# A change to a kernel

A Trainium2 kernel in Tile. Each change is traced through the code before it is run; then its result is given, and at the end why.

## The inputs

From the reference program:

~~~python
D_MODEL = 1024
BATCH = 1
SEQ = 1024
DEPTH = 1
MEM_LEN = 256
GLA_HEADS = 4
GLA_DK = 64
GLA_DV = 128
GLA_RANK = 16
GLA_TAU = 16.0
GLA_CHUNK = 64
GLA_QK = GLA_HEADS * GLA_DK
GLA_V = GLA_HEADS * GLA_DV
FOX_HEADS = 4
FOX_HD = 128
FOX_W = FOX_HEADS * FOX_HD
FOX_BLOCK = 128
MEM_HEADS = 4
MEM_HD = 128
MEM_W = MEM_HEADS * MEM_HD
N_BRANCH = 3
BRANCH_W = 512
D_FF = -(-8 * D_MODEL // (3 * 256)) * 256
EPS = 1e-6
IN_SIZES = (GLA_QK, GLA_QK, GLA_V, GLA_V, GLA_RANK,
            FOX_W, FOX_W, FOX_W, FOX_HEADS,
            MEM_W,
            N_BRANCH * D_MODEL)
IN_WIDTH = sum(IN_SIZES)
IN_OFFSETS = tuple(int(o) for o in np.cumsum(IN_SIZES)[:-1])
kernel_name = "hybrid_gla_fox_mem_parallel_trunk"
_drawn_inputs = setup_inputs
def setup_inputs(seed: int = 0) -> dict:
    key = jax.random.key(seed)
    ks = jax.random.split(key, 24)
    L, D = DEPTH, D_MODEL
    def nrm(k, shape, scale):
        return jax.random.normal(k, shape, jnp.float32) * scale
    def gain(k, shape):
        return 1.0 + 0.02 * jax.random.normal(k, shape, jnp.float32)
    return {
        "x": nrm(ks[0], (BATCH, SEQ, D), 1.0),
        "mem": nrm(ks[1], (BATCH, MEM_LEN, D), 1.0),
        "g_mix": gain(ks[2], (L, D)),
        "w_in": nrm(ks[3], (L, D, IN_WIDTH), D ** -0.5),
        "w_gla_a2": nrm(ks[4], (L, GLA_RANK, GLA_QK), GLA_RANK ** -0.5),
        "b_gla_a": nrm(ks[5], (L, GLA_QK), 0.1),
        "g_gla_out": gain(ks[6], (L, GLA_V)),
        "b_fox_f": nrm(ks[7], (L, FOX_HEADS), 0.1),
        "g_fox_q": gain(ks[8], (L, FOX_HD)),
        "g_fox_k": gain(ks[9], (L, FOX_HD)),
        "g_mem": gain(ks[10], (L, D)),
        "w_mem_kv": nrm(ks[11], (L, D, 2 * MEM_W), D ** -0.5),
        "g_mem_q": gain(ks[12], (L, MEM_HD)),
        "g_mem_k": gain(ks[13], (L, MEM_HD)),
        "b_gate": nrm(ks[14], (L, N_BRANCH * D), 0.1),
        "w_branch": nrm(ks[15], (L, N_BRANCH, BRANCH_W, D), BRANCH_W ** -0.5),
        "w_out": nrm(ks[16], (L, D, D), D ** -0.5),
        "g_ffn": gain(ks[17], (L, D)),
        "w_ffn_gate": nrm(ks[18], (L, D, D_FF), D ** -0.5),
        "w_ffn_up": nrm(ks[19], (L, D, D_FF), D ** -0.5),
        "w_ffn_down": nrm(ks[20], (L, D_FF, D), D_FF ** -0.5),
    }
def setup_inputs(seed=0):
    import zlib
    import numpy as np
    out = dict(_drawn_inputs(seed))
    spreads = {}
    factors = {'g_mix': 3.068,
     'b_gla_a': 3.701,
     'g_gla_out': 8.0,
     'b_fox_f': 5.207,
     'g_fox_q': 8.0,
     'g_fox_k': 8.0,
     'g_mem': 8.0,
     'g_mem_q': 8.0,
     'g_mem_k': 8.0,
     'b_gate': 3.035,
     'g_ffn': 11.713}
    for name, (base, spread) in spreads.items():
        noise = np.random.default_rng([zlib.crc32(name.encode()), seed]).standard_normal(out[name].shape)
        drawn = base * np.exp(spread * noise) if base else spread * noise
        out[name] = __import__('jax').numpy.asarray(drawn.astype(out[name].dtype))
    for name, factor in factors.items():
        out[name] = (out[name] * factor).astype(out[name].dtype)
    return out
~~~

## The kernel

This version passes the check below. Parts that the changes do not touch are left out, as marked.

~~~python
from contextlib import ExitStack
import concourse.bass as bass
import concourse.tile as tile
from concourse import mybir
F32 = mybir.dt.float32
F32R = mybir.dt.float32r
AF = mybir.ActivationFunctionType
ALU = mybir.AluOpType
PSUM = bass.MemoryType.PSUM
DRAM = bass.MemoryType.DRAM
P = 128
S = 1024
D = 1024
KT = 8
M = 256
DFF = 2816
NF = DFF // P
EPS = 1e-6
H2 = (slice(0, 512), slice(512, 1024))
NP = NF // 2
# ... lines 21 to 27 left out
class Lanes:
    def __init__(self):
        self.t, self.lanes, self.n = 0.0, [], 0
    def add(self, gen, rank, filler=False):
        self.n += 1
        self.lanes.append([(filler, rank, self.n), gen, 0.0, None])
        self.lanes.sort(key=lambda x: x[0])
    def run(self, fillers=False):
        while any(fillers or not x[0][0] for x in self.lanes):
# ... lines 37 to 39 left out
            go = [x for x in self.lanes if x[3] is None]
# ... lines 41 to 55 left out
def trunk(tc, xT, memT, wT, wmkv, wmq0, wmq1, wgv, wfox, a2, par, cst, wbr, wout, wfg, wfu, wfd, outT):
    nc = tc.nc
    root = ExitStack()
# ... lines 59 to 61 left out
    cp = pool(root, "const")
# ... lines 63 to 67 left out
    ident = cs[:, 0:P]
    tri = cs[:, P:2 * P]
    after = cs[:, 3 * P:]
    ones = cp.tile([P, P], F32, name="ones")
    mhalf = cp.tile([P, 1], F32, name="mhalf")
    rc = cp.tile([P, KT], F32, name="rc")
    def rsqrt_(out, x, n, inv):
        nc.vector.tensor_scalar(out, x, inv, EPS, ALU.mult, ALU.add)
        nc.gpsimd.tensor_tensor(out, out, mhalf.broadcast_to([P, n]), ALU.pow)
    def row_factors(ssqs, bank, rcol, rb, dg):
        ps = bank()
# ... lines 79 to 87 left out
        for sl in H2:
# ... lines 89 to 101 left out
    hl = [hp_.tile([P, S], F32R, name=f"hl{k}") for k in range(KT)]
# ... lines 103 to 107 left out
    factors = []
# ... lines 109 to 111 left out
        raw = ts_.tile([P, S], F32, tag="raw", bufs=2, name="raw")
        hi = ts_.tile([P, S], F32R, tag="whi", bufs=2, name="whi")
        lo = ts_.tile([P, S], F32R, tag="wlo", bufs=2, name="wlo")
# ... lines 115 to 118 left out
    def t_mm(ps, hi, lo, k, sl, kw=None):
        kw = k if kw is None else kw
        ks = slice(kw * P, (kw + 1) * P)
# ... lines 122 to 144 left out
        raw = tm_.tile([P, 768], F32, tag="raw", bufs=2, name="raw")
        hi = tm_.tile([P, 768], F32R, tag="whi", bufs=5, name="whi")
        lo = tm_.tile([P, 768], F32R, tag="wlo", bufs=5, name="wlo")
# ... lines 148 to 151 left out
    def strip_lane(src, evac):
        w = [tm_load(src[:, sl], 512) for sl in H2]
        pst = [bank("pm", 2), bank("pm", 2)]
# ... lines 155 to 163 left out
        for h, sl in enumerate(H2):
            evac(h, sl, pst[h])
        yield 0, LAG["strip"]
    def mem_group(src, evac):
        pst = [bank("pm", 2), bank("pm", 2)]
# ... lines 169 to 181 left out
    def group_lane(src, n, nm, evac, gate=None):
# ... lines 183 to 196 left out
        nc.scalar.activation(hi, ps, AF.Copy, scale=g)
# ... lines 198 to 213 left out
    ssq = [sp.tile([P, S], F32, name="ssq"), ts_.tile([P, S], F32, tag="gz", bufs=1, name="ssq_b")]
# ... lines 215 to 218 left out
    def w0_load(pl, src, n, *tags):
        raw, hi, lo = (pl.tile([P, n], t, tag=tag, bufs=b, name="w0") for t, tag, b in tags)
        def part(a, b, c):
            nc.sync.dma_start(raw[:, a:b], src[:, c + a:c + b])
            nc.vector.tensor_copy(hi[:, a:b], raw[:, a:b])
            nc.vector.tensor_tensor(lo[:, a:b], raw[:, a:b], hi[:, a:b].bitcast(F32), ALU.subtract)
# ... lines 225 to 229 left out
    for k in range(KT):
        xr = sp.tile([P, S], F32, tag="xr", bufs=5, name="xr")
        g = pr[:, C_GMIX + k:C_GMIX + k + 1]
        for sl in H2 if k == 0 else (slice(0, S),):
# ... lines 234 to 247 left out
        sq = sp.tile([P, S], F32, tag="sq", bufs=2, name="sq") if k > 1 else ssq[k]
# ... lines 249 to 256 left out
    z0 = [sp.tile([P, S], F32, tag="sq", bufs=2, name="z0") for j in range(2)]
    for j in range(2):
        for h, sl in enumerate(H2):
# ... lines 260 to 263 left out
        yield from row_factors(ssq[:1], lambda: bank("at", 3), rc, rbc, sp.tile([P, S], F32, tag="xr", bufs=5, name="diag"))
# ... lines 265 to 273 left out
    def mem_lane():
        for q in range(2):
# ... lines 276 to 280 left out
            sq = sp.tile([P, 4, M], F32, tag="xr", bufs=5, name="msq")
# ... lines 282 to 285 left out
        ps = bank("at", 3)
# ... lines 287 to 289 left out
        ready = []
# ... lines 291 to 318 left out
    lanes.add(gate_lane(range(2, 24)), 9, filler=True)
# ... lines 320 to 358 left out
    def cross_lane(units):
        for h, u in units:
            yield lambda: qT[h, u // 2][2] if (h, u // 2) in qT else None
            qa, qb, _ = qT[h, u // 2]
# ... lines 363 to 404 left out
        yield from group_lane(wmq1, M, KT, mq_evac(1), gate=lambda m: 0 if crossed[0] >= (3 if m < 4 else 7) else None)
# ... lines 406 to 420 left out
    at = [gp.tile([P, 512], F32, name=f"at{i}") for i in range(2)]
# ... lines 422 to 433 left out
    def gla_pair(pair):
# ... lines 435 to 437 left out
        for sl in H2:
# ... lines 439 to 442 left out
        nc.scalar.activation(e, e, AF.Exp, scale=-1.0)
# ... lines 444 to 446 left out
        for sl in H2:
            nc.vector.tensor_tensor_scan(cum[:, sl], smask, z[:, sl], 0.0, ALU.mult, ALU.add)
        last = chunks(cum)[:, :, 63:64]
# ... lines 450 to 456 left out
        gate = [gp.tile([P, S], F32, tag="gate", bufs=2, name="gate") for h in range(2)]
# ... lines 458 to 467 left out
        nc.scalar.activation(eb, eb, AF.Exp, scale=1.0 / 16)
        nc.vector.tensor_tensor(ko, kk, eb, ALU.mult)
        ec = gp.tile([P, S], F32, tag="gt", bufs=3, name="ec")
        nc.scalar.activation(ec, cum, AF.Exp, scale=-1.0 / 16)
        nc.vector.tensor_tensor(kk, kk, ec, ALU.mult)
        ea = gp.tile([P, S], F32, tag="gt", bufs=3, name="ea")
        nc.scalar.activation(ea, cum, AF.Exp, scale=1.0 / 16)
# ... lines 475 to 498 left out
        for hf in range(2):
# ... lines 500 to 547 left out
            def out_norm(hf=hf, osb=osb, oss=oss):
# ... lines 549 to 552 left out
                for h in range(2):
                    yield lambda h=h: 0 if len(gated) > h else None
                    ps = bank("at", 3)
                    for t in range(4):
                        nc.tensor.transpose(ps[:, t * P:(t + 1) * P], osb[:, h, t, :], ident)
                    gsl = gate[h][:, H2[hf]]
                    hd = pair * 2 + h
                    nc.vector.scalar_tensor_tensor(gsl, ps, gs[:, hd:hd + 1], gsl, ALU.mult, ALU.mult)
                    nc.sync.dma_start(y_d[hd][:, H2[hf]], gsl)
                    yield 430, LAG["bank"]
                ends.append(lanes.t)
            lanes.add(out_norm(), 0)
        yield lambda: 0 if len(ends) == 2 else None
    def forget_lane():
        z, e = (gp.tile([P, KT, 4], F32, name=f"lf{i}") for i in range(2))
        nc.vector.tensor_tensor(z, gf[:, :, 16:20], pr[:, C_BF:C_BF + 4].unsqueeze(1).broadcast_to([P, KT, 4]), ALU.add)
        nc.scalar.activation(e, z, AF.Abs)
        nc.scalar.activation(e, e, AF.Exp, scale=-1.0)
# ... lines 571 to 574 left out
        nc.vector.scalar_tensor_tensor(z, z, 0.0, e, ALU.min, ALU.subtract)
        nc.vector.tensor_copy(lf, z.unsqueeze(1).broadcast_to([P, 4, KT, 4]))
# ... lines 577 to 581 left out
        ps = bank("at", 3)
        nc.tensor.matmul(ps[:, :P], after, fl(lf), start=True, stop=False)
        nc.tensor.matmul(ps[:, :P], ones, fl(later), start=False, stop=True)
        rs = gp.tile([P, 2 * P], F32, name="rs")
        nc.scalar.copy(rs[:, :P], ps[:, :P])
        yield 430, 1500
        ps = bank("at", 3)
        nc.tensor.transpose(ps[:, :P], rs[:, :P], ident)
        nc.scalar.copy(rs[:, P:], ps[:, :P])
# ... lines 591 to 595 left out
    G.close()
    F = ExitStack()
    fp = pool(F, "fox", side="right")
    identr = fp.tile([P, P], F32R, name="identr")
    negr = fp.tile([P, P], F32R, name="negr")
    nc.gpsimd.tensor_copy(identr, ident)
# ... lines 602 to 604 left out
    def fox_evac(h):
        now, out = {}, qkv[h]
        def evac(m, ps):
            t = m % 4
            if t == 0:
                now["raw"] = fp.tile([P, 4, M], F32, tag="qk", bufs=2, name="qk")
                now["ss"] = fp.tile([P, 8], F32, tag="ss", bufs=2, name="ss")
                out["v"].append((fp.tile([P, 4, P], F32R, tag="vh", bufs=3, name="vh"),
# ... lines 613 to 615 left out
            nc.scalar.activation(raw[:, t, :], ps[:, :M], AF.Copy, scale=r)
# ... lines 617 to 619 left out
            if t == 3:
                def queries_keys():
                    rsqrt_(ss, ss, 8, 1.0 / P)
                    rv = raw.rearrange("p t (h c) -> p (t h) c", c=P)
                    nc.vector.tensor_tensor(rv, rv, ss.unsqueeze(2).broadcast_to([P, 8, P]), ALU.mult)
                    yield 0, LAG["fox_q"]
                    for w, (nm, g, bufs) in enumerate((("q", gs[:, 4:5], 2), ("k", pr[:, C_FK:C_FK + 1], 3))):
                        ps2 = bank("at", 3)
                        for i in range(4):
                            nc.tensor.transpose(ps2[:, i * P:(i + 1) * P], raw[:, i, w * P:(w + 1) * P], ident)
# ... lines 630 to 632 left out
                        out[nm].append((a, b, lanes.t + LAG["split"]))
# ... lines 634 to 636 left out
    def fox_proj_lane():
        for h in range(4):
            def gate(m, h=h):
                if m % 4:
                    return 0
                return 0 if done[0] >= (4 * h - 2 if m == 0 else 4 * h) else None
            yield from group_lane(wfox[h], 384, KT, fox_evac(h), gate=gate)
    def fox_lane():
        tail = None
        for h in range(4):
            for j in range(4):
# ... lines 648 to 651 left out
                nc.sync.dma_start(R[:, :W].rearrange("p (t k) -> p t k", k=P), r_d[j:j + 1, :2 * j + 2, h, :].broadcast_to([P, 2 * j + 2, P]))
                nc.gpsimd.tensor_tensor(R[:, W - P:W], R[:, W - P:W], cs[:, 2 * P:3 * P], ALU.add)
                pp = []
                for t in range(2):
# ... lines 656 to 662 left out
                    for c in range(nch):
                        n = min(512, w - c * 512)
                        ka, kb = kvq["k"][c][:2]
                        ps = bank("at", 3)
# ... lines 667 to 671 left out
                        cc = slice(c * 512, c * 512 + n)
                        nc.vector.tensor_tensor_reduce(sc[:, cc], ps[:, :n], R[:, cc], 1.0,
                                                       -3.0e38 if c == 0 else mx[:, c - 1:c], ALU.add, ALU.max, mx[:, c:c + 1])
                        yield 3 * max(n, 256) / 2.4 + 54, 0
                    nc.vector.tensor_scalar(mx[:, 2:3], mx[:, nch - 1:nch], -1.0, None, ALU.mult)
                    nc.scalar.activation(sc[:, :w], sc[:, :w], AF.Exp, bias=mx[:, 2:3], accum_out=sm)
                    nc.vector.reciprocal(sm, sm)
                    nc.vector.tensor_scalar(sc[:, :w], sc[:, :w], sm, None, ALU.mult)
                    pp.append(sc)
# ... lines 681 to 686 left out
                for kp in range(j + 2):
                    if kp <= j:
                        pt = bank("at", 3)
                        n = 512 if kp < j else 384
                        for kb in range(2):
                            for t in range(2):
                                if kp == j and kb == 1 and t == 0:
                                    continue
                                c = kb * M + t * P if n == 512 or kb == 0 else M
                                ks = (2 * kp + kb) * P
                                nc.tensor.transpose(pt[:, c:c + P], pp[t][:, ks:ks + P], ident)
                        a = fp.tile([P, 512], F32R, tag="pa", bufs=2, name="pa")
                        b = fp.tile([P, 512], F32R, tag="pb", bufs=2, name="pb")
                        nc.scalar.copy(a[:, :n], pt[:, :n])
                        nc.vector.tensor_tensor(b[:, :n], pt[:, :n], a[:, :n].bitcast(F32), ALU.subtract)
                        def pv(h=h, j=j, kp=kp, n=n, a=a, b=b, o=o, v=kvq["v"]):
                            for kb in range(2):
                                va, vb = (x[:, (2 * kp + kb) % 4, :] for x in v[(2 * kp + kb) // 4])
                                sl = slice(kb * M, min(n, kb * M + M))
# ... lines 706 to 709 left out
                            if kp == j:
                                y = fp.tile([P, M], F32, tag="y", bufs=2, name="y")
                                nc.scalar.copy(y, o)
                                nc.sync.dma_start(y_d[4 + h][:, j * M:(j + 1) * M], y)
                        wait.append((pv, lanes.t + 428 + LAG["fox_pt"]))
# ... lines 715 to 730 left out
    F.close()
    TM.close()
    lanes.run(True)
    def load_split(pl, src, n, tag, rb, hb, lb=None):
        raw = pl.tile([P, n], F32, tag=tag + "r", bufs=rb, name="raw")
        nc.sync.dma_start(raw, src)
        hi = pl.tile([P, n], F32R, tag=tag + "h", bufs=hb, name="hi")
        lo = pl.tile([P, n], F32R, tag=tag + "l", bufs=lb or hb, name="lo")
        nc.scalar.copy(hi, raw)
        nc.vector.tensor_tensor(lo, raw, hi.bitcast(F32), ALU.subtract)
        return hi, lo
    def mm3(pst, hi, lo, xs, first, last, more=False):
        for ps, (a, _) in zip(pst, xs):
            nc.tensor.matmul(ps, hi, a, start=first, stop=False, skip_group_check=more)
        for ps, (_, b) in zip(pst, xs):
            nc.tensor.matmul(ps, hi, b, start=False, stop=False, skip_group_check=more)
        for ps, (a, _) in zip(pst, xs):
# ... lines 748 to 758 stand in the diff
        raw = yp.tile([P, S], F32, tag="yr", bufs=2, name="raw")
        nc.sync.dma_start(raw, src)
        y_n[0] += 1
        if y_n[0] % 5 == 0:
            return split(fifth(), fifth(), raw)
        return split(yp.tile([P, S], F32R, tag="yh", bufs=4, name="hi"), yp.tile([P, S], F32R, tag="yl", bufs=4, name="lo"),
                     raw)
    def split(hi, lo, raw):
        nc.scalar.copy(hi, raw)
        nc.vector.tensor_tensor(lo, raw, hi.bitcast(F32), ALU.subtract)
        return hi, lo
# ... lines 770 to 783 stand in the diff
            for jj in range(4):
# ... lines 785 to 791 stand in the diff
                    for k in range(4):
                        c = (j2 * 4 + k) * P
                        mm3(pst, hi[:, c:c + P], lo[:, c:c + P], [(ys[k][0][:, s], ys[k][1][:, s]) for s in H2],
# ... lines 795 to 879 stand in the diff
            if first:
                self.at = {"A11": (*first, 0), "A12": (*first, 512)}
        def load(self):
            self.ra, self.rb = w4(), w4()
            nc.sync.dma_start(self.ra, self.src[:, 0:S])
            nc.sync.dma_start(self.rb, self.src[:, S:2 * S])
        def a(self):
# ... lines 887 to 943 stand in the diff
        banks = {}
        for i, (bk, an, bn) in enumerate(SEQ):
            first = bk not in banks
            if first:
                banks[bk] = bank8()
            ps = banks[bk]
            for k in range(nk):
                (ah, al), (bh, bl) = A(an, k), B(bn, k)
                mm3([ps], ah, al, [(bh, bl)], first and k == 0, k == nk - 1, not first)
                if k == nk - 1:
                    reads[i](ps)
                yield
    hB = lambda name, k: hops[name, k]
    class Pair:
# ... lines 958 to 963 stand in the diff
                nc.scalar.copy(t[i][l], ps)
            return read
        def plus(self, t, i, l, then):
            def read(ps):
                add(t[i][l], ps, t[i][l])
                then(i, l)
            return read
        def reads(self, t, then, last):
            return [self.keep(t, 0, 0), self.plus(t, 0, 0, then), self.keep(t, 0, 1), self.keep(t, 1, 1),
# ... lines 973 to 991 stand in the diff
            sub(t4, b21, t2)
            for i, t in enumerate((b11, b21, t2, t1, t3, b22, t4)):
                nc.gpsimd.dma_start(act_d[p][i], t)
    class Sums:
        def __init__(self, p):
            self.p, ta, tb = p, w4(), w4()
            self.t = [t[:, s] for t in (ta, tb) for s in H2]
            for o in range(4):
                nc.sync.dma_start(self.t[o].rearrange("p (j c) -> p j c", c=P),
                                  wfd[:, p, :, o, :].rearrange("j p c -> p j c"))
        def make(self):
            a11, a12, a22, a21 = self.t
            add(a22, a21, a22)
            sub(a21, a11, a21)
            sub(a11, a22, a11)
            sub(a12, a12, a11)
            for o, t in enumerate((a11, a22, a21, a12)):
                nc.gpsimd.dma_start(sum_d[self.p][:, :, o, :].rearrange("j p c -> p j c"),
                                    t.rearrange("p (j c) -> p j c", c=P))
    ORDER = ("B11", "B21", "T2", "T1", "T3", "B22", "T4")
    acc = [[None, None] for j in range(KT)]
# ... lines 1013 to 1062 stand in the diff
            ops[x] = split(hi, lo, lo.bitcast(F32))
        del raw[:k]
# ... lines 1065 to 1155 stand in the diff
                              wfd[jj, p0:p0 + n, :, 0:2, :].rearrange("n p o c -> p n o c"))
            for w in range(2):
                for q in range(n):
                    nc.sync.dma_start(self.raws[1 + w][:, q, :].rearrange("p (o c) -> p o c", c=P),
                                      sum_d[p0 + q][jj, :, 2 * w:2 * w + 2, :])
            nc.sync.dma_start(self.raws[3], wfd[jj, p0:p0 + n, :, 2, :].rearrange("n p c -> p n c"))
# ... lines 1162 to 1168 stand in the diff
                    "A22": (3, 0)}[name]
            return tuple(t[:, k, o:o + P] for t in self.hl[w])
    steps = [(b, jj, sum(DOWN[:b]), n) for b, n in enumerate(DOWN) for jj in range(4)]
    share = lambda i, n: 7 * n * (i + 1) // 11 - 7 * n * i // 11
    da = tc.manual_schedule(engines={mybir.EngineType.DVE, mybir.EngineType.Activation})
    da.__enter__()
    pairs += [Pair() for p in range(2, NP)]
    strip = [g0, u0, g1] + [Strip(w[p]) for p in range(1, NP) for w in (wfg, wfu)][1:]
    strip[3].load()
    for n in range(2, 2 * NP):
        p, up = n // 2, n % 2
        end = n == 2 * NP - 1
        q = q2 if n == 2 else pairs[p].up(strip[n].get) if up else pairs[p].gate(strip[n].get)
        nxt = None if end else strip[n + 1]
        if end:
# ... lines 1184 to 1193 stand in the diff
                sums.make()
            if i == 0 and up and p == 4:
                sums = Sums(0)
            if i == 3 and up and p == 4:
                sums.make()
            if end:
                left(name, 4)
                if i in (2, 4, 5, 6):
                    wts.part()
                if i > 1:
                    part(share(i - 2, DOWN[0]))
            else:
                if i == 2:
                    nxt.a()
                if i == 4:
                    nxt.b()
                if i == 5:
                    nxt.c_sums()
                    nxt.d()
                if i == 6:
                    nxt.c()
# ... lines 1215 to 1220 stand in the diff
        wts = Weights(*steps[s_ + 1][1:]) if s_ + 1 < len(steps) else None
        j1, j2 = jj, jj + 4
        if b == 1:
            xs = {j: w4() for j in (j1, j2)}
            for j, x in xs.items():
                for h, sl in enumerate(H2):
                    nc.sync.dma_start(x[:, sl], x_d[j][h])
        if jj == 1 and not end:
            need(p0 + n, DOWN[b + 1])
        def into(j, h, done):
            def read(ps):
                if acc[j][h] is None:
                    acc[j][h] = cell("acc")
                    nc.scalar.copy(acc[j][h], ps)
                    return
                t = acc[j][h]
                add(t, ps, t)
                if done and end:
                    nc.sync.dma_start(outT[j][:, H2[h]], t)
            return read
        q = products(w.get, lambda name, k: ops[name, p0 + k], n,
                     [into(j1, 0, False), into(j1, 0, True), into(j1, 1, False), into(j2, 1, False),
                      into(j2, 1, True), into(j1, 1, True), into(j2, 0, True)])
        for i, (_, _, name) in enumerate(SEQ):
            go(q, n)
            if jj == 0 and i < 6:
                part(share(5 + i, n))
            if jj == 3 and not end:
                left(name, n)
            if s_ == 1 and i == 1:
                pairs[NP - 1].store(NP - 1)
            if b == 1 and i in (3, 5):
                j = j1 if i == 3 else j2
                for h, sl in enumerate(H2):
                    add(acc[j][h], acc[j][h], xs[j][:, sl])
            if wts and i in (2, 4, 5, 6):
                wts.part()
            if i > 1 and jj == 3 and not end:
                part(share(i - 2, DOWN[b + 1]))
        go(q)
    da.__exit__(None, None, None)
    pe.__exit__(None, None, None)
    root.close()
def kernel(**inputs):
# ... lines 1265 to 1268 left out
    cc = np.ascontiguousarray
    def strips(w):
        k, n = w.shape[0] // P, w.shape[1] // P
        return cc(w.reshape(k, P, n, P).transpose(2, 1, 0, 3)).reshape(n, P, k * P)
    def group(w):
        return cc(w.reshape(4, 2, P, w.shape[1]).transpose(0, 2, 1, 3)).reshape(4, P, 2 * w.shape[1])
    def pairs(w):
        n = w.shape[1] // 256
        return cc(w.reshape(2, 4, P, n, 2, P).transpose(3, 2, 4, 0, 1, 5)).reshape(n, P, 2 * S)
    cols = lambda v: cc(v.reshape(-1, P).T)
# ... lines 1279 to 1282 left out
    sl = lambda v, i, n=P: v[:, i * n:(i + 1) * n]
# ... lines 1284 to 1287 left out
    cst[:, 2 * P:3 * P] = np.where(idx[None, :] > idx[:, None], -1e30, 0.0)
# ... lines 1289 to 1293 left out
    ins = {
        "xT": cc(a["x"][0].T).reshape(KT, P, S),
        "memT": cc(a["mem"][0].T.reshape(2, 4, P, M).transpose(0, 2, 1, 3)),
        "wT": np.concatenate([strips(np.concatenate([sl(gq, p), sl(gk, p), sl(gg, 2 * p), sl(gg, 2 * p + 1)], axis=1))
                              for p in range(2)] + [strips(bg)]),
        "wmkv": np.stack([group(sl(a["w_mem_kv"][0], g, M)) for g in (0, 2, 1, 3)]),
        "wmq0": group(np.concatenate([mq[:, :M], ga1, ff], axis=1)),
        "wmq1": group(mq[:, M:]),
        "wgv": np.stack([group(sl(gv, p, M)) for p in range(2)]),
        "wfox": np.stack([group(np.concatenate([sl(fq, h), sl(fk, h), sl(fv, h)], axis=1)) for h in range(4)]),
# ... lines 1304 to 1311 stand in the diff
                  .transpose(3, 1, 2, 0, 4)),
    }
    nc = bacc.Bacc("TRN2", target_bir_lowering=False, num_devices=1)
    aps = [nc.dram_tensor(f"in_{n}", v.shape, mybir.dt.from_np(v.dtype), kind="ExternalInput").ap()
           for n, v in ins.items()]
    aps.append(nc.dram_tensor("outT", (KT, P, S), F32, kind="ExternalOutput").ap())
    with tile.TileContext(nc, schedule_with_timeline_sim=True) as tc:
        trunk(tc, *aps)
    r = run_bass_kernel_spmd(nc, [{f"in_{n}": v for n, v in ins.items()}], core_ids=[0])
    return cc(r.results[0]["outT"].reshape(D, S).T).reshape(1, S, D)
~~~

## The check

Each version is built for the chip and then run in the instruction-level simulator with its race detector on. The run must end, and the outputs must be finite and agree with the reference within bounds. A version can fail by a data race, a semaphore race, a deadlock, NaN or inf, wrong values, a read of memory that it has not written, or a refusal by the build. The simulator fills memory that was never written with NaN and refuses most reads of bytes that still belong to an earlier tile. Tile gives a tile its slot at its first write; tiles of one tag take their slots in the order in which the code first writes them, while other ready work may be reordered; a deadlock over slots is found when the kernel is built. The race detector takes semaphore waits and drains, with what follows from them, as order. Queue order serves between TensorE's matmuls and transposes, except in the row-tile case below; on another engine it does not order a compute instruction's write after an earlier compute instruction's read, whatever the distance. It also counts as data races, when nothing orders them, two engines on one PSUM bank and 32-partition quadrant, reads included; two matmuls from different row tiles of one tiling mode into one bank and quadrant; and two Pool instructions in which different Q7 cores both read or both write the same 16 partitions, the cores being counted from each operand's start partition. A wait on an engine's compute instruction covers its earlier compute instructions. Most reads of SBUF or PSUM bytes last written under another tensor's name are refused, padding included.

## Change 1, to the kernel above

~~~diff
--- before.py
+++ after.py
@@ -748,11 +748,15 @@
             nc.tensor.matmul(ps, lo, a, start=False, stop=last, skip_group_check=more)
     A.close()
     ap_ = pool(root, "acc", side="right")
+    fp_ = pool(root, "factors", side="right")
+    rb = fp_.tile([P, S], F32, name="rb")
+    nc.gpsimd.memset(rb, 0.0)
     Y = ExitStack()
     wp = pool(Y, "wstage", side="right")
     load_w = lambda src: load_split(wp, src, S, "w", 2, 2)
     yp = pool(Y, "y", side="right")
     y5 = pool(Y, "y5", side="right")
+    wx = pool(Y, "w_first", side="right")
     fifth = lambda: y5.tile([P, S], F32R, tag="fifth", bufs=2, name="fifth")
     y_n = [0]
     def load_y(src):
@@ -770,14 +774,25 @@
     ps8 = pool(root, "ps8", space=PSUM)
     bank8 = lambda: ps8.tile([P, 512], F32, tag="ps", bufs=8, name="ps")
     xp = pool(root, "weights")
-    four = lambda tag, dt=F32R: xp.tile([P, S], dt, tag=tag, bufs=2, name=tag)
-    two = lambda tag, dt=F32R, name=None: xp.tile([P, 512], dt, tag=tag, bufs=2, name=name or tag)
-    cell = lambda name: ap_.tile([P, 512], F32, tag="cell", bufs=18, name=name)
-    acc = [[cell("acc") for h in range(2)] for k in range(KT)]
-    BM = ExitStack()
-    mp = pool(BM, "merged")
-    mgh = [mp.tile([P, S], F32R, name=f"mgh{k}") for k in range(KT)]
-    mgl = [mp.tile([P, S], F32R, name=f"mgl{k}") for k in range(KT)]
+    one = lambda pl, tag, dt=F32R, n=1, w=S: pl.tile([P, w], dt, tag=tag, bufs=n, name=tag)
+    a4 = lambda: (one(xp, "ah"), one(xp, "al"))
+    s2_ = lambda: (one(xp, "s2h"), one(xp, "s2l"))
+    hp1 = pool(root, "h2a")
+    hp2 = pool(root, "h2b")
+    RING = {"B11": hp1, "B21": hp1, "T2": hp2, "T1": hp2}
+    slot = lambda name: tuple(RING[name].tile([P, 512], F32R, tag=name + x, bufs=4, name=name + x) for x in "hl")
+    cell = lambda name: ap_.tile([P, 512], F32, tag="cell", bufs=16, name=name)
+    add = lambda o, a, b: nc.vector.tensor_tensor(o, a, b, ALU.add)
+    sub = lambda o, a, b: nc.vector.tensor_tensor(o, a, b, ALU.subtract)
+    mul = lambda o, a, b: nc.vector.tensor_tensor(o, a, b, ALU.mult)
+    cells = lambda name: {(j, h): cell(name) for js, h in ((range(4), 0), (range(4), 1), (range(4, 8), 1), (range(4, 8), 0))
+                          for j in js}
+    am = cells("am")
+    mg = {}
+    def half_split(name, k, raw):
+        mg[name, k] = hi, lo = slot(name)
+        nc.scalar.activation(hi, raw, AF.Copy, scale=0.5)
+        nc.vector.scalar_tensor_tensor(lo, raw, 0.5, hi.bitcast(F32), ALU.mult, ALU.subtract)
     def merge_lane():
         for n, br in enumerate((2, 0, 1)):
             ys = [load_y(y_d[br * 4 + k]) for k in range(4)]
@@ -785,7 +800,7 @@
                 tgs = [wp.tile([P, S], F32, tag="tg", bufs=2, name="tg") for j2 in range(2)]
                 hi, lo = load_w(wbr[br, jj])
                 for j2 in range(2):
-                    j = jj * 2 + j2
+                    j = jj + 4 * j2
                     tg = tgs[j2]
                     nc.sync.dma_start(tg, tg_d[br * 8 + j])
                     pst = [bank8(), bank8()]
@@ -795,85 +810,45 @@
                             k == 0, k == 3)
                     for h, s in enumerate(H2):
                         if n == 0:
-                            nc.vector.scalar_tensor_tensor(acc[j][h], tg[:, s], 1.0, pst[h], ALU.add, ALU.mult)
+                            nc.vector.scalar_tensor_tensor(am[j, h], tg[:, s], 1.0, pst[h], ALU.add, ALU.mult)
                         else:
                             nc.vector.scalar_tensor_tensor(tg[:, s], tg[:, s], 1.0, pst[h], ALU.add, ALU.mult)
-                            nc.gpsimd.tensor_tensor(acc[j][h], acc[j][h], tg[:, s], ALU.add)
-                        if n == 2:
-                            nc.scalar.activation(mgh[j][:, s], acc[j][h], AF.Copy, scale=0.5)
-                            nc.vector.scalar_tensor_tensor(mgl[j][:, s], acc[j][h], 0.5, mgh[j][:, s].bitcast(F32),
-                                                           ALU.mult, ALU.subtract)
+                            nc.gpsimd.tensor_tensor(am[j, h], am[j, h], tg[:, s], ALU.add)
+                    if n == 2 and j2 == 0:
+                        m11, m12 = am[jj, 0], am[jj, 1]
+                        half_split("B11", jj, m11)
+                        sub(m11, m12, m11)
+                        half_split("T1", jj, m11)
+                    if n == 2 and j2 == 1:
+                        m21, m22 = am[jj + 4, 0], am[jj + 4, 1]
+                        half_split("B21", jj, m21)
+                        sub(m11, m22, m11)
+                        half_split("T2", jj, m11)
+                        sub(m12, m22, m12)
+                        sub(m21, m21, m11)
     merge_lane()
-    wout0 = four("l4"), four("l4")
-    raw = wp.tile([P, S], F32, tag="wr", bufs=2, name="raw")
-    nc.sync.dma_start(raw, wout[0])
-    nc.scalar.copy(wout0[0], raw)
-    nc.vector.tensor_tensor(wout0[1], raw, wout0[0].bitcast(F32), ALU.subtract)
+    wo_a, wo_s = a4(), s2_()
+    ra = wp.tile([P, S], F32, tag="wr", bufs=2, name="raw")
+    rb_, sa = (one(wx, "wx", F32, 2) for i in range(2))
+    nc.sync.dma_start(ra, wout[0][:, 0:S])
+    nc.sync.dma_start(rb_, wout[0][:, S:2 * S])
+    split(*wo_a, ra)
+    add(sa[:, 512:], rb_[:, :512], rb_[:, 512:])
+    sub(sa[:, :512], sa[:, 512:], ra[:, :512])
+    split(*wo_s, sa)
     Y.close()
-    hp1 = pool(root, "h2a", side="right")
+    hp3 = pool(root, "h2c", side="right")
+    RING.update({n: hp3 for n in ("T3", "B22", "T4")})
+    xq = pool(root, "weights2", side="right")
+    s3_ = lambda: (one(xq, "s3h"), one(xq, "s3l"))
+    d2_ = lambda: (one(xq, "d2h", n=2, w=512), one(xq, "d2l", n=2, w=512))
     ws = pool(root, "wstage2", side="right")
-    a4 = lambda: (ws.tile([P, S], F32R, tag="ah", bufs=1, name="ah"), ws.tile([P, S], F32R, tag="al", bufs=1, name="al"))
-    w4 = lambda: ws.tile([P, S], F32, tag="w4", bufs=6, name="w4")
-    h4 = lambda: four("h4")
-    l4 = lambda: four("l4")
-    h2 = lambda: two("h2")
-    l2 = lambda: two("l2")
-    add = lambda o, a, b: nc.vector.tensor_tensor(o, a, b, ALU.add)
-    sub = lambda o, a, b: nc.vector.tensor_tensor(o, a, b, ALU.subtract)
-    mul = lambda o, a, b: nc.vector.tensor_tensor(o, a, b, ALU.mult)
+    w4 = lambda dt=F32: ws.tile([P, S], dt, tag="w4", bufs=6, name="w4")
     x_d = [[dp.tile([P, 512], F32, name=f"x_d{j}_{h}") for h in range(2)] for j in range(KT)]
     act_d = [dp.tile([7, P, 512], F32, name=f"act_d{p}") for p in range(NP)]
     sum_d = [dp.tile([4, P, 4, P], F32, name=f"sum_d{p}") for p in range(NP)]
-    x1 = [[None, None] for j in range(KT)]
     hops = {}
     gain = lambda k: pr[:, C_GFFN + k:C_GFFN + k + 1]
-    wo = {0: wout0}
-    def out_w(i):
-        if i < 2 * KT:
-            raw = w4()
-            nc.sync.dma_start(raw, wout[i % KT])
-            wo[i] = split(*(a4() if i % 3 == 1 else (h4(), l4())), raw)
-    out_w(1)
-    def out_half(h):
-        sl = H2[h]
-        ssq = two("l2", F32, "ssq")
-        for j in range(KT):
-            x1[j][h] = x = cell("x1")
-            nc.sync.dma_start(x, xT[j][:, sl])
-            out_w(h * KT + j + 2)
-            hi, lo = wo.pop(h * KT + j)
-            ps = bank8()
-            for k in range(KT):
-                ks = slice(k * P, (k + 1) * P)
-                mm3([ps], hi[:, ks], lo[:, ks], [(mgh[k][:, sl], mgl[k][:, sl])], k == 0, k == KT - 1)
-            add(x, x, ps)
-            nc.gpsimd.dma_start(x_d[j][h], x)
-            sq = two("h2", F32, "sq") if j else ssq
-            nc.scalar.activation(sq, x, AF.Square)
-            if j:
-                add(ssq, ssq, sq)
-            yield ssq
-    def half_factors(ssq):
-        rcol = cp.tile([P, 4], F32, tag="rcol", bufs=2, name="rcol")
-        dg = two("h2", F32, "dg")
-        ps = bank8()
-        for t in range(4):
-            nc.tensor.matmul(ps[:, t:t + 1], ssq[:, t * P:(t + 1) * P], ones[:, 0:1], start=True, stop=True)
-        rsqrt_(rcol, ps[:, :4], 4, 1.0 / D)
-        nc.vector.tensor_tensor(dg.rearrange("p (t c) -> p t c", c=P), ident.unsqueeze(1).broadcast_to([P, 4, P]),
-                                rcol.unsqueeze(2).broadcast_to([P, 4, P]), ALU.mult)
-        yield
-        ps = bank8()
-        nc.tensor.matmul(ps, ones, dg, start=True, stop=True)
-        yield ps
-    def hop(pl, tag, n, src):
-        return split(pl.tile([P, 512], F32R, tag=tag + "h", bufs=n, name=tag + "h"),
-                     pl.tile([P, 512], F32R, tag=tag + "l", bufs=n, name=tag + "l"), src)
-    def early(src):
-        raw = w4()
-        nc.sync.dma_start(raw, src[:, 0:S])
-        return split(ep.tile([P, S], F32R, tag="eh", bufs=2, name="eh"),
-                     ep.tile([P, S], F32R, tag="el", bufs=2, name="el"), raw)
     class Strip:
         def __init__(self, src, first=None):
             self.src, self.at = src, {}
@@ -887,57 +862,30 @@
             if not self.at:
                 h, l = split(*a4(), self.ra)
                 self.at = {"A11": (h, l, 0), "A12": (h, l, 512)}
-        def b(self, own=True):
+        def b_sums(self):
             sa, ra, rb_ = w4(), self.ra, self.rb
             self.s2, s1 = sa[:, :512], sa[:, 512:]
             add(s1, rb_[:, :512], rb_[:, 512:])
             sub(self.s2, s1, ra[:, :512])
-            h, l = split(*((h4(), l4()) if own else a4()), sa)
+            return sa
+        def b(self, own=True):
+            sa = self.b_sums()
+            h, l = split(*(s2_() if own else a4()), sa)
             self.at.update({"S2": (h, l, 0), "S1": (h, l, 512)})
         def c_sums(self):
             self.sb = w4()
             sub(self.sb[:, 512:], self.ra[:, 512:], self.s2)
             sub(self.sb[:, :512], self.ra[:, :512], self.rb[:, :512])
-        def c(self):
-            h, l = split(h4(), l4(), self.sb)
+        def c(self, own=True):
+            h, l = split(*(s3_() if own else s2_()), self.sb)
             self.at.update({"S3": (h, l, 0), "S4": (h, l, 512)})
         def d(self):
-            h, l = split(h2(), l2(), self.rb[:, 512:])
+            h, l = split(*d2_(), self.rb[:, 512:])
             self.at["A22"] = (h, l, 0)
         def get(self, name, k):
             h, l, o = self.at[name]
             o += k * P
             return h[:, o:o + P], l[:, o:o + P]
-    for ssq in out_half(0):
-        if ssq is not None and x1[1][0] is None:
-            E = ExitStack()
-            ep = pool(E, "early", side="right")
-    fac = half_factors(ssq)
-    for j, ssq in enumerate(out_half(1)):
-        if j == 0:
-            next(fac)
-        if j == 1:
-            rb = next(fac)
-        if 1 <= j <= 4:
-            for k in (2 * j - 2, 2 * j - 1):
-                x = x1[k][0]
-                nc.vector.scalar_tensor_tensor(x, x, gain(k), rb, ALU.mult, ALU.mult)
-                hops["B11" if k < 4 else "B21", k % 4] = hop(hp1, "ha", 8, x)
-        if j == 4:
-            e1 = early(wfu[0])
-        if j == 5:
-            e2 = early(wfg[1])
-        if j == 6:
-            g0 = Strip(wfg[0])
-            g0.load()
-            g0.a()
-        x = x1[j][1]
-        nc.scalar.activation(x, x, AF.Copy, scale=gain(j))
-        if j > 3:
-            sub(x, x, x1[j - 4][1])
-    fac = half_factors(ssq)
-    BM.close()
-    hp2 = pool(root, "h2b")
     SEQ = (("b", "A11", "B11"), ("a", "A12", "B21"), ("b", "S2", "T2"), ("c", "S1", "T1"), ("b", "S3", "T3"),
            ("c", "S4", "B22"), ("b", "A22", "T4"))
     def products(A, B, nk, reads):
@@ -958,6 +906,7 @@
         def __init__(self):
             self.g = [[None, None], [None, None]]
             self.u = [[None, None], [None, None]]
+            self.T = None
         def keep(self, t, i, l):
             def read(ps):
                 t[i][l] = cell("t")
@@ -973,19 +922,38 @@
                     self.plus(t, 1, 1, then), self.plus(t, 0, 1, then), last]
         def gate(self, w):
             g = self.g
+            def then(i, l):
+                def act():
+                    t, r = g[i][l], rb[:, H2[l]]
+                    mul(t, t, r)
+                    nc.scalar.activation(t, t, AF.Silu)
+                    nc.gpsimd.tensor_tensor(t, t, r, ALU.mult)
+                if late is None:
+                    act()
+                else:
+                    late.append(act)
             def last(ps):
-                g[1][0] = cell("t")
-                nc.scalar.activation(g[1][0], ps, AF.Silu)
-            return products(w, hB, 4, self.reads(g, lambda i, l: nc.scalar.activation(g[i][l], g[i][l], AF.Silu), last))
+                t, r = cell("t"), rb[:, H2[0]]
+                g[1][0] = t
+                mul(t, ps, r)
+                nc.scalar.activation(t, t, AF.Silu)
+                nc.gpsimd.tensor_tensor(t, t, r, ALU.mult)
+            return products(w, hB, 4, self.reads(g, then, last))
         def up(self, w):
             g, u = self.g, self.u
             def last(ps):
                 u[1][0] = cell("t")
                 mul(u[1][0], ps, g[1][0])
-            return products(w, hB, 4, self.reads(u, lambda i, l: mul(u[i][l], u[i][l], g[i][l]), last))
+            def then(i, l):
+                act = lambda: mul(u[i][l], u[i][l], g[i][l])
+                if late is None:
+                    act()
+                else:
+                    late.append(act)
+            return products(w, hB, 4, self.reads(u, then, last))
         def store(self, p):
             (b11, b12), (b21, b22) = self.u
-            t1, t2, t3, t4 = (cell("T") for i in range(4))
+            t1, t2, t3, t4 = self.T or [cell("T") for i in range(4)]
             sub(t1, b12, b11)
             sub(t2, b22, t1)
             sub(t3, b22, b12)
@@ -1013,50 +981,21 @@
     ops = {}
     wanted = []
     raw = []
-    free = {"ha": 0, "hb": 0, "hc": 0}
+    free = dict.fromkeys(ORDER, 0)
     def feed():
         for x in list(wanted):
             name, p = x
-            pl, tag, n = ring(name)
-            if free[tag]:
-                free[tag] -= 1
+            if free[name]:
+                free[name] -= 1
                 wanted.remove(x)
-                hi = pl.tile([P, 512], F32R, tag=tag + "h", bufs=n, name=tag + "h")
-                lo = pl.tile([P, 512], F32R, tag=tag + "l", bufs=n, name=tag + "l")
+                hi, lo = slot(name)
                 nc.sync.dma_start(lo.bitcast(F32), act_d[p][ORDER.index(name)])
                 raw.append((x, hi, lo))
     def need(p0, n):
         wanted.extend((name, p) for _, _, name in SEQ for p in range(p0, p0 + n))
         feed()
     def left(name, n):
-        free[ring(name)[1]] += n
-        feed()
-    def part(k=99):
-        for x, hi, lo in raw[:k]:
-            ops[x] = split(hi, lo, lo.bitcast(F32))
-        del raw[:k]
-    ORDER = ("B11", "B21", "T2", "T1", "T3", "B22", "T4")
-    acc = [[None, None] for j in range(KT)]
-    ops = {}
-    wanted = []
-    raw = []
-    free = {"ha": 0, "hb": 0, "hc": 0}
-    def feed():
-        for x in list(wanted):
-            name, p = x
-            pl, tag, n = ring(name)
-            if free[tag]:
-                free[tag] -= 1
-                wanted.remove(x)
-                hi = pl.tile([P, 512], F32R, tag=tag + "h", bufs=n, name=tag + "h")
-                lo = pl.tile([P, 512], F32R, tag=tag + "l", bufs=n, name=tag + "l")
-                nc.sync.dma_start(lo.bitcast(F32), act_d[p][ORDER.index(name)])
-                raw.append((x, hi, lo))
-    def need(p0, n):
-        wanted.extend((name, p) for _, _, name in SEQ for p in range(p0, p0 + n))
-        feed()
-    def left(name, n):
-        free[ring(name)[1]] += n
+        free[name] += n
         feed()
     def part(k=99):
         for x, hi, lo in raw[:k]:
@@ -1065,91 +1004,171 @@
     def go(gen, n=99):
         for _ in zip(range(n), gen):
             pass
+    ve = tc.manual_schedule(engines={mybir.EngineType.DVE, mybir.EngineType.Activation})
+    ve.__enter__()
+    wo = [Strip(w) for w in wout]
+    wo[0].at = {"A11": (*wo_a, 0), "A12": (*wo_a, 512), "S2": (*wo_s, 0), "S1": (*wo_s, 512)}
+    g0, u0, g1 = Strip(wfg[0]), Strip(wfu[0]), Strip(wfg[1])
     pairs = [Pair(), Pair()]
-    g0.b()
-    g0.c_sums()
-    g0.c()
-    g0.d()
-    u0, g1 = Strip(wfu[0], e1), Strip(wfg[1], e2)
-    q0, q1, q2 = pairs[0].gate(g0.get), pairs[0].up(u0.get), pairs[1].gate(g1.get)
-    def raw_lo(name, k, raw):
-        pl, tag, n = ring(name)
-        hi = pl.tile([P, 512], F32R, tag=tag + "h", bufs=n, name=tag + "h")
-        lo = pl.tile([P, 512], F32R, tag=tag + "l", bufs=n, name=tag + "l")
-        nc.scalar.copy(hi, raw)
-        hops[name, k] = hi, lo
-        return lambda: sub(lo, raw, hi.bitcast(F32))
-    def staggered(name, work, between=None):
-        last = None
-        for k in range(4):
-            raw = work(k)
-            lo = raw_lo(name, k, raw)
-            if last:
-                last()
-            last = lo
-            if between and k == 1:
-                between()
-        last()
-    def t2_sum(k):
-        t3, t2 = x1[k + 4][1], t2s[k]
-        mul(t3, t3, rb)
-        add(t2, t3, x1[k][0])
-        return t2
-    def t1_sum(k):
-        b12, t1 = x1[k][1], x1[k][0]
-        mul(b12, b12, rb)
-        sub(t1, b12, t1)
-        return t1
-    def b22_sum(k):
-        add(x1[k][1], x1[k + 4][1], x1[k][1])
-        return x1[k][1]
-    def t4_sum(k):
-        sub(x1[k + 4][0], x1[k + 4][0], t2s[k])
-        return x1[k + 4][0]
-    ve = tc.manual_schedule(engines={mybir.EngineType.DVE})
-    ve.__enter__()
-    go(q0, 4)
-    next(fac)
-    go(q0, 4)
-    rb = next(fac)
-    t2s = [t[:, s] for t in (w4(), w4()) for s in H2]
-    ring = lambda name: RING.get(name, (hp2, "hb", 16))
-    RING = {"B11": (hp1, "ha", 8), "B21": (hp1, "ha", 8)}
-    staggered("T2", t2_sum)
-    go(q1, 8)
+    late = []
+    x1 = cells("x1")
+    def load_x(j, h, eng=nc.sync):
+        eng.dma_start(x1[j, h], xT[j][:, H2[h]])
+    def ready(j, h):
+        x, sl = x1[j, h], H2[h]
+        nc.gpsimd.dma_start(x_d[j][h], x)
+        sq = bank8()
+        nc.scalar.activation(sq, x, AF.Square)
+        add(rb[:, sl], rb[:, sl], sq)
+        nc.scalar.activation(x, x, AF.Copy, scale=gain(j))
+    def out_reads(j):
+        def plus(i, h, last):
+            def read(ps):
+                x = x1[j + 4 * i, h]
+                add(x, x, ps)
+                if last:
+                    ready(j + 4 * i, h)
+            return read
+        return [plus(0, 0, False), plus(0, 0, True), plus(0, 1, False), plus(1, 1, False), plus(1, 1, True),
+                plus(0, 1, True), plus(1, 0, True)]
+    def op(name, k, raw):
+        hops[name, k] = split(*slot(name), raw)
+    def ops_of(name, ks, make=None):
+        where = {"B11": (0, 0), "T1": (0, 0), "T2": (0, 0), "T3": (0, 1), "B21": (4, 0), "T4": (4, 0), "B22": (4, 1)}
+        j, h = where[name]
+        lo = None
+        for k in ks:
+            raw = x1[k + j, h]
+            if make:
+                make(k)
+            hi, l = hops[name, k] = slot(name)
+            nc.scalar.copy(hi, raw)
+            if lo:
+                lo()
+            lo = lambda l=l, raw=raw, hi=hi: sub(l, raw, hi.bitcast(F32))
+        lo()
+    t1 = lambda k: sub(x1[k, 0], x1[k, 1], x1[k, 0])
+    t2 = lambda k: sub(x1[k, 0], x1[k + 4, 1], x1[k, 0])
+    t3 = lambda k: sub(x1[k, 1], x1[k + 4, 1], x1[k, 1])
+    t4 = lambda k: nc.gpsimd.tensor_tensor(x1[k + 4, 0], x1[k + 4, 0], x1[k, 0], ALU.subtract)
+    first = range(3)
+    wo[0].load()
+    load_x(0, 0)
+    for k in range(4):
+        half_split("T3", k, am[k, 1])
+    load_x(0, 1, nc.gpsimd)
+    wo[1].load()
+    mB = lambda name, k: mg[name, k]
+    e1 = None
+    for n in range(4):
+        q = products(wo[n].get, mB, 4, out_reads(n))
+        nxt = wo[n + 1] if n < 3 else g0
+        for i, (_, _, name) in enumerate(SEQ):
+            go(q, 4)
+            if n == 0 and i == 0:
+                wo[0].b_sums()
+                wo[0].c_sums()
+                wo[0].c()
+            if n == 0 and i == 1:
+                for k in range(4):
+                    half_split("B22", k, am[k + 4, 1])
+                load_x(4, 1, nc.gpsimd)
+                wo[0].d()
+            if n == 0 and i == 3:
+                for k in range(4):
+                    half_split("T4", k, am[k + 4, 0])
+                load_x(4, 0, nc.gpsimd)
+            if n == 3:
+                if i == 0:
+                    ops_of("B11", first)
+                if i == 1:
+                    ops_of("B21", first)
+                if i == 2:
+                    ops_of("B11", [3])
+                if i == 3:
+                    e1 = w4(F32R), w4(F32R)
+                    ops_of("T1", first, t1)
+                    split(*e1, e_raw)
+                    u0.at = {"A11": (*e1, 0), "A12": (*e1, 512)}
+            if i == 2:
+                nxt.a()
+            if i == 4:
+                nxt.b()
+            if n == 3 and i == 4:
+                ops_of("T2", first, t2)
+                for k in first:
+                    t4(k)
+            if i == 5:
+                nxt.c_sums()
+                nxt.d()
+            if i == 6 and n < 3:
+                nxt.c()
+            for m in [1] if n == 0 and i == 3 else [2] if n == 0 and i == 6 else [3] if n == 1 and i == 2 else []:
+                for j, h in ((m, 0), (m, 1), (m + 4, 1), (m + 4, 0)):
+                    load_x(j, h)
+            if i == 6 and n == 2:
+                e_raw = w4()
+                nc.sync.dma_start(e_raw, wfu[0][:, 0:S])
+            if i == 6 and n < 3:
+                (wo[n + 2] if n < 2 else g0).load()
+        go(q)
+    q0, q1, q2 = pairs[0].gate(g0.get), pairs[0].up(u0.get), None
+    rcol = cp.tile([P, KT], F32, name="rcol")
     u0.load()
-    u0.b(False)
-    staggered("T1", t1_sum)
-    go(q2, 8)
-    E.close()
-    hp3 = pool(root, "h2c")
-    RING["T4"] = (hp3, "hc", 4)
+    ops_of("T1", [3], t1)
+    ops_of("B21", [3])
+    ops_of("T2", [3], t2)
+    t4(3)
     go(q0, 4)
     go(q1, 4)
-    staggered("T3", lambda k: x1[k + 4][1])
-    u0.c_sums()
+    ps = bank8()
+    for t in range(KT):
+        nc.tensor.matmul(ps[:, t:t + 1], rb[:, t * P:(t + 1) * P], ones[:, 0:1], start=True, stop=True)
+    rsqrt_(rcol, ps[:, :KT], KT, 1.0 / D)
+    ops_of("T3", range(4), t3)
+    nc.vector.tensor_tensor(rb.rearrange("p (t c) -> p t c", c=P), ident.unsqueeze(1).broadcast_to([P, KT, P]),
+                            rcol.unsqueeze(2).broadcast_to([P, KT, P]), ALU.mult)
     go(q0, 4)
     go(q1, 4)
-    staggered("B22", b22_sum, lambda: (u0.c(), u0.d()))
+    pst = [bank8(), bank8()]
+    for ps, sl in zip(pst, H2):
+        nc.tensor.matmul(ps, ones, rb[:, sl], start=True, stop=True)
+    for ps, sl in zip(pst, H2):
+        nc.scalar.copy(rb[:, sl], ps)
+    u0.b(False)
+    g0.c()
+    go(q0, 4)
+    late.pop(0)()
+    go(q0, 4)
+    ops_of("B22", range(4))
+    for act in late:
+        act()
+    late = None
+    u0.c_sums()
+    go(q1, 8)
+    u0.c(False)
+    u0.d()
+    g1.load()
+    go(q0, 4)
+    ops_of("T4", range(4))
+    go(q1, 4)
+    g1.a()
     go(q0, 4)
     go(q1, 4)
-    staggered("T4", t4_sum)
-    go(q0, 4)
-    go(q1, 4)
-    g1.load()
     g1.b()
     go(q0, 4)
     go(q1, 4)
     g1.c_sums()
+    g1.d()
     g1.c()
-    g1.d()
     ve.__exit__(None, None, None)
+    q2 = pairs[1].gate(g1.get)
     class Weights:
         def __init__(self, jj, p0, n):
             self.n = n
             three = lambda t: t[:, :n * 2 * P].rearrange("p (n c) -> p n c", c=2 * P)
-            one = lambda t: t[:, :n * P].rearrange("p (n c) -> p n c", c=P)
-            self.forms = [three] * 3 + [one]
+            single = lambda t: t[:, :n * P].rearrange("p (n c) -> p n c", c=P)
+            self.forms = [three] * 3 + [single]
             self.raws = [f(w4()) for f in self.forms]
             self.hl = []
             nc.sync.dma_start(self.raws[0].rearrange("p n (o c) -> p n o c", c=P),
@@ -1162,7 +1181,7 @@
         def part(self):
             i = len(self.hl)
             f = self.forms[i]
-            h, l = (f(t) for t in (a4() if i == 0 else (h4(), l4()) if i < 3 else (h2(), l2())))
+            h, l = (f(t) for t in (a4, s2_, s3_, d2_)[i]())
             self.hl.append(split(h, l, self.raws[i]))
         def get(self, name, k):
             w, o = {"A11": (0, 0), "A12": (0, P), "S2": (1, 0), "S1": (1, P), "S3": (2, 0), "S4": (2, P),
@@ -1184,10 +1203,8 @@
             wts = Weights(*steps[0][1:])
             need(0, DOWN[0])
         for i, (_, _, name) in enumerate(SEQ):
-            if n == 2 and i < 2:
-                continue
             go(q, 4)
-            if i == (2 if n == 2 else 0) and not up:
+            if i == 0 and not up:
                 pairs[p - 1].store(p - 1)
                 sums = Sums(p)
             if i == 3 and not up:
@@ -1215,6 +1232,7 @@
                     if n + 2 < 2 * NP:
                         strip[n + 2].load()
         go(q)
+    pairs[NP - 1].T = [cell("T") for i in range(4)]
     for s_, (b, jj, p0, n) in enumerate(steps):
         end = p0 + n == NP
         w = wts
@@ -1304,8 +1322,8 @@
         "a2": cc(a["w_gla_a2"][0]),
         "par": cc(par),
         "cst": cst,
-        "wbr": cc(a["w_branch"][0].reshape(3, 4, P, 4, 2, P).transpose(0, 3, 2, 4, 1, 5)).reshape(3, 4, P, S),
-        "wout": strips(a["w_out"][0]),
+        "wbr": cc(a["w_branch"][0].reshape(3, 4, P, 2, 4, P).transpose(0, 4, 2, 3, 1, 5)).reshape(3, 4, P, S),
+        "wout": cc(a["w_out"][0].reshape(2, 4, P, 2, 4, P).transpose(4, 2, 3, 0, 1, 5)).reshape(4, P, 2 * S),
         "wfg": pairs(a["w_ffn_gate"][0]),
         "wfu": pairs(a["w_ffn_up"][0]),
         "wfd": cc(a["w_ffn_down"][0].reshape(NP, 2, P, 2, 4, P)[:, [0, 1, 1, 0], :, [0, 0, 1, 1]]
~~~

### Trace

**Step 1, the hunks in order.**
- Merge set-up: new right pools `factors` (`rb`, zeroed on Pool) and `w_first`.
- Pools: tags `ah/al/s2h/s2l` in `weights`; `h2a`, `h2b` hold per-name rings of 4; `cell` falls from 18 to 16; `acc` becomes `am`; `merged` goes.
- Merge loop: `j = jj + 4 * j2`; operands are split by name.
- Tail: `wo_a`, `wo_s`, then right pools `h2c`, `weights2`, `wstage2`. `out_half`, `half_factors`, `early` go.
- `Strip`: `b_sums`, fixed tags. `Pair`: `T`, scaling by `rb`, deferred `late`.
- `free` per name; duplicate definitions go.
- The output projection becomes seven products per strip, under manual DVE and ACT order.
- `Weights` tags; main loop no longer skips for `n == 2`; `pairs[NP-1].T`; host layouts of `wbr` and `wout`.

**Step 2, space.** The total is close to the limit, so in KiB.
- Merge before: cells 36, `wstage` 32, `y` 40, `y5` 8, `weights` 24 (h4 8, l4 8, h2 4, l2 4), `merged` 64: 204.
- Merge after: cells 32, `rb` 4, `wstage` 32, `y` 40, `y5` 8, `w_first` 8, `weights` 16, `h2a` 32, `h2b` 32: 204, or 208,896 bytes.
- Later phase: cells 32, `rb` 4, `weights` 16, `h2a` and `h2b` 64, `h2c` 48, `weights2` 8+8, `wstage2` 24: 204 again.
- Constants: `rcol` was 2 tiles of 16 bytes and is one of 32. `cs` is 2 KiB, `ones` 512 bytes, the parameter tiles small, some of them unseen.

The Trainium skill's SBUF page gives about 208 KiB usable. The peak equals the peak of the version that builds, byte for byte in the pools summed above.

**Step 3, host layouts.** `wout` becomes (o, p, oh, kh, k, c). Columns 0:512 are oh0/kh0 (A11), 512:1024 are A12, and the second S holds A21, A22. That is the `Strip` layout, and output tile `n + 4*oh` is what `x1[j + 4 * i, h]` addresses. `wbr` becomes (br, o, p, oh, k, c); `c = (j2 * 4 + k) * P` with `j = jj + 4 * j2` reads oh=j2. `tg_d[br * 8 + j]` follows the true j.

**Step 4, merged operands.** Is an in-place sum taken too early? For jj=0: B11 is split from m11, then m11=m12−m11 (T1) is split. With j2=1, B21 is split, m11=m22−T1 (T2) is split, m12=m22−m12 (T3), m21=m21−T2 (T4). Left over are `am[k,1]`=T3, `am[k+4,1]`=B22, `am[k+4,0]`=T4, which are what the three later `half_split` calls name. The signs agree with `store`.

**Step 5, reads.** Bank b carries M1, +S2T2, +S3T3, +A22T4; a carries A12B21; c carries S1T1, +S4B22. `out_reads` adds b and a to (0,0), b (U2) to (0,1), c to (1,1), b to (1,1), c to (0,1), b to (1,0). This is the same index list as `Pair.reads`. `ready` runs once per tile, at i=1, 4, 5, 6.

**Step 6, cells under fixed order.** Can an `x1` load wait for a slot freed only later?
- `load_x(0,0)`: `am[k,0]` has finished after T4's subtraction m21−T2, so 4 are free. T3 frees 4 more, then (0,1).
- n=0, i=1: B22 frees 4, then (4,1) loads, needed at i=3. i=3: T4 frees the last 4, then (4,0), needed at i=6.
- m=1 loads at n=0 i=3, m=2 at i=6, m=3 at n=1 i=2. All 16 are held.
- Before `q0`: `t2` and `t4(3)` end `x1[k,0]`, 4 free. g00 and u00 take 2; T3 frees 4; g01, g11; B22 frees 4; u01, u11; T4 frees the rest before g10, u10.
- Last phase: at s_=1, i=1 there are 5 acc, 4 u and 4 T: 13 of 16. The pre-made `T` takes slots only at first write.

No wait points forward in the printed order.

**Step 7, weight slots.** `ah/al`: `nxt.a()` at i=2 follows A11, A12. `s2`: `nxt.b()` at i=4 follows S2, S1. `s3`: `nxt.c()` at i=6 follows S3, S4. `d2` has 2.
For the mixed start, `u0.b(False)` takes `a4` after q0 i=1; `u0.c(False)` takes `s2` after q0 i=3; `g1.a()` follows q1 i=3; `g1.b()` follows q1 i=5; `g1.c()` and `g1.d()` follow q0 i=6. `Weights.part` at 2, 4, 5, 6 has the same spacing, S4 having been read by i=5.

**Step 8, `w4`, 6 slots.** wo0 2 + wo1 2 + sa + sb = 6 at n=0 i=0, then falls to 2. At n=3: `e_raw`, g0 2, `e1` 2 = 5; `e_raw` ends; sa makes 5, sb 6; then `e1` 2 + sb = 3. `u0.load()` 5, `u0.b` 6, `g0.c()` 5, `u0.c_sums` 6 at most. It reaches exactly 6 and each release is earlier in code.

**Step 9, hop operands.** At n=3, B11 for k=0..2 is written after i=0, and B11[3] after `ready(3,0)` at i=1. B21 for 0..2 is after i=1; T1 is after i=3, T2 after i=4, each behind its last `mg` read. `x1[3,1]` is ready at i=5, `x1[7,1]` at i=4, `x1[7,0]` at i=6, and their T1, B21, T2 come after the loop. `t4(3)` overwrites `x1[7,0]` only after B21[3]. T3 reads `x1[k+4,1]` without changing it, so B22 is intact.

**Step 10, the norm.** The memset writes `rb` before the first `add(rb...)`. Each half receives eight squares; each DVE add has a single PSUM input, and ACT writes `sq` to PSUM in fp32, which the PSUM page permits. The last `ready` precedes the row-sum matmuls. `rb` then becomes the diagonal, then the broadcast factor.
Which reads want the factor? q0 i=1 and q1 i=1 defer into `late`. `late.pop(0)()` runs after both copies into `rb`, doing g00; u00 follows. q0 i=4 onward acts at once with `late = None`. The gate gives silu(r·g)·r and up multiplies raw u, so r enters once per factor, as the unscaled hops require. The Pool multiplies touch only SBUF tiles starting at partition 0.

**Step 11, PSUM.** q0 and q1 hold at most b and c each, with a transient a, plus `ps` or the two of `pst`: under 8. The eight one-column matmuls use separate columns, so clearing bits leaves earlier data.

**Step 12, feeding.** `free` gains 4 per name, or n at `jj == 3`. With 28 items, 12 are split before the next block, then 15, 17, 20, 22, 25, 28, against needs of 4, 8, 12, 16, 20, 24, 28. A leftover slot per name alters the order of `raw` but still meets each need. DOWN is not printed. `act_d[NP-1]` is stored at s_=1, before b=1 asks for it. No `ring(` remains in the printed code.

**Step 13, names.** `one` is renamed inside `Weights`; `late` and `rb` are closures set before use. `for w in wout` iterates an access pattern, and no printed line shows that form elsewhere; it stays a small doubt.

**Step 14, weighing.** No fault stands. The riskiest access is the deferred use of `rb` in the first pair; `late.pop(0)()` standing after `nc.scalar.copy(rb[:, sl], ps)` closes it. The tight places are `w4` and the cells under manual order, both counted to fit. The forecast is a pass.

Verdict before the run: it passes the check (chance of passing: 82 in 100).

### Result

The version passed the check.

## Why change 1 passed

A near version deadlocked:

~~~text
DeadlockException: Deadlock detected!
Tile t_9144 (needed by I-9145, InstTensorCopy from kernel.py::913) is waiting for a slot of tag 'cell' of pool 'acc' (bufs=16); all of that tag's slots are held by x1_8394, x1_8395, x1_8396, x1_8397, x1_8398, x1_8399, x1_8400, x1_8401, x1_8402, x1_8403, x1_8404, x1_8405, x1_8406, x1_8407, x1_8408, x1_8409.
If the tiles on a line above must be live at the same time, raise bufs= for their tag or give some of them another tag.
  line 1333, in kernel: with tile.TileContext(nc, schedule_with_timeline_sim=True) as tc:
~~~

From that version to this one:

~~~diff
--- before.py
+++ after.py
@@ -1051,5 +1051,5 @@
     t2 = lambda k: sub(x1[k, 0], x1[k + 4, 1], x1[k, 0])
     t3 = lambda k: sub(x1[k, 1], x1[k + 4, 1], x1[k, 1])
-    t4 = lambda k: sub(x1[k + 4, 0], x1[k + 4, 0], x1[k, 0])
+    t4 = lambda k: nc.gpsimd.tensor_tensor(x1[k + 4, 0], x1[k + 4, 0], x1[k, 0], ALU.subtract)
     first = range(3)
     wo[0].load()
@@ -1097,4 +1097,6 @@
             if n == 3 and i == 4:
                 ops_of("T2", first, t2)
+                for k in first:
+                    t4(k)
             if i == 5:
                 nxt.c_sums()
@@ -1117,4 +1119,5 @@
     ops_of("B21", [3])
     ops_of("T2", [3], t2)
+    t4(3)
     go(q0, 4)
     go(q1, 4)
@@ -1148,5 +1151,5 @@
     g1.load()
     go(q0, 4)
-    ops_of("T4", range(4), t4)
+    ops_of("T4", range(4))
     go(q1, 4)
     g1.a()
~~~

The change could most easily have broken on the 16 `cell` slots at the first feed-forward product. Without an earlier `t4`, all 16 `x1` tiles are live by then. At the first `go(q0, 4)`, `keep` writes a new tile, `t[i][l] = cell("t")`, through `nc.scalar.copy(t[i][l], ps)`.

In this version `for k in first:` with `t4(k)`, and then `t4(3)`, stand before that call. `t4` is the last reader of `x1[k, 0]`, which holds T2 by then, so four slots come free. The first gate and up cells take two, and `ops_of("T3", range(4), t3)` frees four more.

The near version ran `ops_of("T4", range(4), t4)` much later, after q0's fifth product. That kept `x1[k, 0]` alive. T3, B22 and T4 kept the other twelve. The message lists sixteen `x1` holders and a waiting tile `t_9144` written by an InstTensorCopy, likely the copy in `keep`. Under the manual DVE and Activation order that copy cannot wait for a later `t4`.

The rule comes from the message: a tile waits for a slot of its tag, and every slot is held. T4's value is unchanged: `x1[k + 4, 0]` holds the finished B21 and `x1[k, 0]` holds T2 when `t4` reads them; and B21 is split before `x1[k + 4, 0]` is overwritten.

On a chip. No chip run of this version is shown, and a pass in the simulator leaves that open.

The trace in hindsight. Step 6 decided it: it names `t4(3)` as ending `x1[k,0]` and counts four free cells before q0. The final step ranked the deferred `rb` use as riskiest, though the near run failed on the cells.

Step 8 is false in "`u0.b` 6, `g0.c()` 5, `u0.c_sums` 6 at most". `e1` is read only by q1's first two products, both issued before `u0.b(False)`. The counts are 4, 3 and 4. In what step 8 counts, the peak of six stands at n=0, i=0 and at n=3, i=5.

Step 12 rests on the unprinted `DOWN` and step 2 partly on unseen constant tiles. The result settles the space total and the doubt on `for w in wout`.

To carry over. When a change holds every slot of a tag with long-lived tiles and fixes engine order, find for each new tile of that tag the last reader that frees a slot, and check that it stands earlier in the code.
